# A change to a kernel

A Trainium2 kernel in raw Bass. Each change is traced through the code before it is run; then its result is given, and at the end why.

## The inputs

From the reference program:

~~~python
D_MODEL = 2048
BATCH = 1
SEQ = 256
DEPTH = 1
ATTN_WIDTH = D_MODEL // 2
ATTN_HEAD_DIM = 128
N_ATTN_HEADS = ATTN_WIDTH // ATTN_HEAD_DIM
SSM_WIDTH = D_MODEL - ATTN_WIDTH
SSM_HEAD_DIM = 64
N_SSM_HEADS = SSM_WIDTH // SSM_HEAD_DIM
N_SSM_GROUPS = 2
SSM_HEADS_PER_GROUP = N_SSM_HEADS // N_SSM_GROUPS
D_STATE = 128
SSM_CONV = 4
SSM_CHUNK = 256
SSM_CONV_CH = SSM_WIDTH + 2 * N_SSM_GROUPS * D_STATE
MOBA_BLOCK = 256
MOBA_TOPK = 3
MOBA_Q_CHUNK = 32
REL_BUCKETS = 32
REL_MAX_DIST = 128
FFN_DIM = 5632
FFN_CONV = 3
IN_COLS = 3 * ATTN_WIDTH + 2 * SSM_WIDTH + 2 * N_SSM_GROUPS * D_STATE + N_SSM_HEADS
EPS = 1e-6
GRID_W = 64
MEM_LEN = 256
NA_HEADS = 8
NA_HEAD_DIM = 128
NA_WIDTH = NA_HEADS * NA_HEAD_DIM
NA_ROWS_MAX = 8
NA_COLS = 16
MLA_HEADS = 8
MLA_Q_RANK = 512
MLA_KV_RANK = 256
MLA_NOPE_DIM = 128
MLA_ROPE_DIM = 64
MLA_V_DIM = 128
MLA_QK_DIM = MLA_NOPE_DIM + MLA_ROPE_DIM
MLA_WIDTH = MLA_HEADS * MLA_V_DIM
ROPE_THETA = 10000.0
Q_BLOCK = 128
X_HEADS = 4
def setup_inputs(seed=0):
    out = dict(first_inputs(seed))
    for name, value in second_inputs(seed + 1).items():
        if name != "x":
            out[name + "_2"] = value
    return out
def setup_inputs(seed=0):
    import zlib
    import numpy as np
    out = dict(_drawn_inputs(seed))
    spreads = {}
    factors = {'norm_mix_g': 2.761,
     'conv_ssm_b': 8.0,
     'd_skip': 4.111,
     'ssm_norm_g': 3.47,
     'norm_ffn_g': 3.278,
     'conv_ffn_b': 8.0,
     'ln_mix_2': 2.926,
     'q_norm_2': 8.0,
     'kv_norm_2': 4.916,
     'na_out_norm_2': 5.122,
     'mla_out_norm_2': 5.479,
     'ln_mem_2': 8.0,
     'mem_norm_2': 8.0,
     'ln_ffn_2': 5.037,
     'final_norm_2': 2.789}
    for name, (base, spread) in spreads.items():
        noise = np.random.default_rng([zlib.crc32(name.encode()), seed]).standard_normal(out[name].shape)
        drawn = base * np.exp(spread * noise) if base else spread * noise
        out[name] = __import__('jax').numpy.asarray(drawn.astype(out[name].dtype))
    for name, factor in factors.items():
        out[name] = (out[name] * factor).astype(out[name].dtype)
    return out
~~~

## The kernel

This version passes the check below. Parts that the changes do not touch are left out, as marked.

~~~python
from contextlib import ExitStack
import numpy as np
import concourse.bass as bass
from concourse import mybir
F32 = mybir.dt.float32
F32R = mybir.dt.float32r
I32 = mybir.dt.int32
ALU = mybir.AluOpType
ACT = mybir.ActivationFunctionType
AX_X = mybir.AxisListType.X
P = 128
D = 2048
S = 256
# ... lines 14 to 17 left out
TILE = 2048
HALF = TILE // 2
RAW = 4
SLOTS = 4
HD = 128
NH = 8
XH = 4
STATE_HEADS = 16
REL = 512
GRID = 64
STREAM = [("xk", 16), ("xv", 16), ("xs", 8), ("dt", 1), ("bz", 12), ("qkv", 24), ("wb", 8), ("wa", 8), ("up", 88), ("down", 44),
          ("win2", 32), ("uq", 3), ("ukv", 2), ("wa2", 8), ("wb2", 8), ("xq", 16), ("xo", 16), ("gu", 88),
          ("down2", 44)]
T0, _t = {}, 0
for _name, _n in STREAM:
    T0[_name] = _t
    _t += _n
# ... lines 35 to 42 stand in the diff
    _g += _n
ADA_ORDER = [1, 0, 2, 4, 3, 5]
ADA_PSUM = 7
ADA_RINGS = [(80, [13312, 14336, 8192, 9216]), (112, [13312, 14336, 0, 1024]), (140, [13312, 14336, 10240, 15360]),
             (160, [13312, 14336, 6144, 7168]), (192, [13312, 14336])]
ADA_AT, ADA_TURN, ADA_LAST, ADA_SEM = [], [], [], []
# ... lines 49 to 82 left out
def al_before(name):
    return AL0[name]
def moba_at(u):
    return AL0["moba"] + u if u < 2 else AL0["moba2"] + u - 2
def tmp_before(name):
    return TMP0[name]
K0 = {"mem": 0, "mix": 4, "ffn": 8, "lnmix": 12, "qkv": 20, "lnmem": 22, "lnffn": 26}
# ... lines 90 to 96 stand in the diff
           18: [H0["wa2"] + 3], 19: [H0["wa2"] + 4], 20: [H0["wa2"] + 5, H0["wa2"] + 6],
           **{_i: [H0["wa2"] + _i - 14] for _i in range(21, 32)}}
def ssm_until(h):
# ... lines 100 to 111 left out
def block_program(nc, stream, ada, xT, memT, vecs, consts, onehot, relb, rpb_dram, fin_row, out, rel_small,
                  rel_dram, k_dram, v_dram):
    ctx = ExitStack()
    with ctx:
        def sb(name, shape, dt=F32):
# ... lines 117 to 120 left out
        w_hi = sb("w_hi", [P, SLOTS, HALF], F32R)
        w_lo = sb("w_lo", [P, SLOTS, HALF], F32R)
        res = sb("res", [P, 16, S])
        a_both = sb("a_both", [P, 16, 2, S], F32R)
        a_hi, a_lo = a_both[:, :, 0, :], a_both[:, :, 1, :]
# ... lines 126 to 142 left out
        q_r, k_r = region(0), region(1)
# ... lines 144 to 147 left out
        qx_r, kx_r = region(0, 16), region(2, 16)
# ... lines 149 to 160 left out
        ps = ctx.enter_context(nc.psum_tensor("ps", [P, 8, 512], F32))
        tab_row = stage_v[0:8, 0:REL]
        dt_row = stage_v[0:16, REL:REL + S]
        def xtok(t, lo, n):
            half, at = lo // 512, lo % 512
            return stage_v[:, lo:lo + n] if t == 0 else v_r[:, half, 512 + at:512 + at + n]
        scratch = arena[:, 14336:15360]
        row_a, row_b, row_c = rstd[:, 0:S], rstd[:, S:2 * S], rstd[:, 2 * S:3 * S]
# ... lines 169 to 180 left out
        def over_chunks(row, n):
            return row.unsqueeze(1).broadcast_to([P, n, S])
# ... lines 183 to 203 left out
        hi_ready, lo_ready = sem("hi_ready"), sem("lo_ready")
        half_used = sem("half_used")
        evac = [sem("evac0"), sem("evac1")]
# ... lines 207 to 211 left out
        tmp_ready, ah_ready, al_ready = sem("tmp_ready"), sem("ah_ready"), sem("al_ready")
# ... lines 213 to 246 left out
        def const(name, a=0, b=None):
            width = dict(CONST)[name]
# ... lines 249 to 254 stand in the diff
            return work[:, 2048 + g % 2 * 1024:3072 + g % 2 * 1024].rearrange("p (c t) -> p c t", t=S)
        def acc_tok(G):
# ... lines 257 to 259 left out
        def ada_slot(n):
            at = ADA_AT[n] - 15360
# ... lines 262 to 272 left out
        def _(sp):
            def stream_tile(t, first=False, i=None, step=4):
                if not first:
                    sp.wait_ge(lo_ready, 2 * t - 2 * RAW + 2 if i is None else i * 2 * step + (2 * t - 2 * RAW + 2))
                sp.dma_start(raw[:, t % RAW], stream[t if i is None else i * step + t])\
                  .then_inc(raw_landed[t % RAW], 16)
            def ada_row(n):
# ... lines 280 to 287 left out
                if ADA_AT[n] == 15360 and n < ADA_Q + 4:
                    sp.wait_ge(al_ready, al_before("mix") + 4)
# ... lines 290 to 307 left out
            for t in range(4, T0["up"]):
# ... lines 309 to 313 left out
                if 14 <= t < 18:
                    q = t - 14
                    sp.dma_start(res[:, 4 * q:4 * q + 4, :], xT[:, 4 * q:4 * q + 4, :]).then_inc(s_res[q], 16)
# ... lines 317 to 343 left out
            stream_tiles(T0["win2"] + 6, T0["gu"])
# ... lines 345 to 349 left out
            stream_tiles(T0["gu"] + 6, TILES)
# ... lines 351 to 372 left out
        def _(act):
            def hi(h, base):
# ... lines 375 to 385 left out
            def his(base, n, h=None):
                for i in range(n):
                    hi(h, base + i)
# ... lines 389 to 400 left out
            def operand(name, q, at, free):
                k = tmp_before(name) + q
                act.wait_ge(tmp_ready, k + 1)
                act.wait_ge(half_used, free)
                act.copy(a_hi[:, at:at + 4, :], tmp_of(k)).then_inc(ah_ready, 1)
# ... lines 406 to 509 left out
            hx, hb, hq = H0["xs"], H0["bz"], H0["qkv"]
            def rel_rows(j):
                dst = bass.AP(rel_dram.tensor, 2 * j * P * REL, [[REL, P], [P * REL, 2], [1, REL]])
# ... lines 513 to 542 left out
            def qkv_out(g):
# ... lines 544 to 550 left out
                if g < 4:
                    act.copy(region(0, 16)[:, 4 * g:4 * g + 4, :], acc(G)).then_inc(evac[G % 2], 1)
# ... lines 553 to 555 left out
            def mixs_high(q):
                act.wait_ge(y_scaled, q + 1)
                act.wait_ge(half_used, hq + 46 + 2 * q)
                act.copy(a_hi[:, 8 + 4 * q:12 + 4 * q, :], z_r[:, 4 * q:4 * q + 4, :]).then_inc(ah_ready, 1)
# ... lines 560 to 617 left out
            beside(moba_until(15), H0["wa"])
            def residual_ready(name):
                def wait(q):
# ... lines 621 to 628 stand in the diff
            for q in range(3):
                his(ha + 4 + 4 * q, 4)
                residual_ready("wa")(q)
# ... lines 632 to 642 left out
            act.activation(row_b, ps[:, 4, 0:S], ACT.Ln, scale=1.0 / D, bias=small[:, 36:37]).then_inc(log_ready, 1)
            act.wait_ge(log_ready, 1)
            act.activation(row_a, row_b, ACT.Exp, scale=-0.5).then_inc(root_ready, 1)
            for c in range(16):
                act.wait_ge(fs_ready, c + 1)
                if c == 0:
                    act.wait_ge(half_used, hu)
# ... lines 650 to 652 left out
            def ffn_silu(par, G, i=None):
                act.wait_ge(evac[G % 2], G // 2 + 1 if i is None else i + (G // 2 + 1))
                act.activation(conv[:, par, 0:2, :], conv[:, par, 0:2, :], ACT.Silu).then_inc(silu_ready, 1)
            def hidden_high(name, n):
# ... lines 657 to 662 left out
                act.wait_ge(half_used, H0[name] + (2 * n - 6 if n < 2 else 4 * (n - 1) + late))
                quad, a = n % 11, (n % 2) * 4
                act.copy(a_hi[:, a:a + 4, :], hidden[:, 4 * quad:4 * quad + 4, :]).then_inc(hs_ready, 1)
# ... lines 666 to 678 left out
            def second_sums(name, g, i=None):
                halves = H0[name] + 8 * g + 8
                act.wait_ge(half_used, halves if i is None else i * 16 + halves)
                taken = g - 1 if name == "up" else 22 + g - 3
                if taken > 0:
                    act.wait_ge(two_added, taken if i is None else i * 2 + taken)
                act.copy(low_sums(g), acc_two(g + (name == "gu"))[:, :, 1, :]).then_inc(lc_ready, 1)
# ... lines 686 to 721 left out
            hw2, hu2 = H0["win2"], H0["uq"]
# ... lines 723 to 752 left out
            def side(i):
                if i == 2:
                    act.wait_ge(tmp_ready, t_qkv + 1)
                    act.wait_ge(half_used, hw2 + 58)
                    act.copy(a_hi[:, 8:12, :], ckv_r[:, 0:4, :]).then_inc(ah_ready, 1)
                if i == 3:
                    act.wait_ge(tmp_ready, t_qkv + 2)
                    act.wait_ge(half_used, hw2 + 59)
                    act.copy(a_hi[:, 12:14, :], ckv_r[:, 4:6, :]).then_inc(ah_ready, 1)
# ... lines 762 to 787 left out
            hb2, hx = H0["wb2"], H0["xq"]
            his(hb2 + 5, 2)
            act.wait_ge(r_ready, NORM["mla"])
            act.wait_ge(al_ready, al_before("mla") + 8)
# ... lines 792 to 821 left out
                ins.then_inc(exp_done, 1)
            def copies_x(u):
# ... lines 824 to 830 stand in the diff
                u = 24 + x
# ... lines 832 to 845 stand in the diff
                elif x == 2:
                    xo_high(x, x_out())
                else:
                    act.wait_ge(half_used, hx + 32)
                    act.copy(a_hi[:, 12:14, :], x_out()[:, 0:2, :]).then_inc(ah_ready, 1)
                    act.wait_ge(o_ready, u + 2)
                    act.copy(a_hi[:, 14:16, :], x_out()[:, 2:4, :]).then_inc(ah_ready, 1)
                his(h0 + 9, 2)
            ho, hg = H0["xo"], H0["gu"]
            def ffn_gain(q):
                residual_ready("xo")(q)
                with_gain("lnffn", q, lambda j: col("lnffn_g", 4 * q + j))
            his(ho + 11, 15)
# ... lines 859 to 871 stand in the diff
            his(hg + 4, 2)
            square2(K0["lnffn"] + 2, res_quad(2))
            his(hg + 6, 1)
            square2(K0["lnffn"] + 3, res_quad(3))
            his(hg + 7, 5)
            def gate_silu(par, g, i=None):
                act.wait_ge(gs_ready, g + 1 if i is None else i * 2 + (g + 1))
# ... lines 879 to 912 left out
            def fin2_square(q, t):
                at = 2048 + q % 2 * 1024 + 512 * t
# ... lines 915 to 939 left out
        def _(pe):
            def wait_half(h, i=None, step=0):
                pe.wait_ge(lo_ready, h + 1 if i is None else i * step + (h + 1))
            def half_T(h, out4, c0, first, last, chunks=4, inc=True):
                for k in range(2):
                    for f in range(chunks):
# ... lines 946 to 949 left out
                        pe.matmul(o, w_hi[:, h % SLOTS, w], a_lo[:, c0 + k, :], start=False, stop=False,
                                  skip_group_check=True)
                        mm = pe.matmul(o, w_lo[:, h % SLOTS, w], a_hi[:, c0 + k, :], start=False,
                                       stop=last and k == 1, skip_group_check=True)
                mm.then_inc(half_used, 1)
            def half_two(h, g, c0, first, last, chunks_ready=None, turned=0):
                for k in range(2):
                    if chunks_ready is not None:
                        pe.wait_ge(fl_ready, chunks_ready + k)
                    for f in range(4):
                        w = slice(k * 512 + f * P, k * 512 + (f + 1) * P)
                        o = acc_two(g + turned)[:, f]
                        pe.matmul(o, w_hi[:, h % SLOTS, w], a_both[:, c0 + k], start=first and k == 0,
                                  stop=False, skip_group_check=True)
# ... lines 964 to 969 stand in the diff
                pe.wait_ge(evac[G % 2], n if i is None else i + n)
                for s in range(8):
                    wait_half(h0 + s, i, 16)
                    half_two(h0 + s, g, 2 * s, s == 0, s == 7, turned=int(name == "gu"))
            def half_N(h, out2, c0, first, last, width=512):
# ... lines 975 to 984 left out
                mm.then_inc(half_used, 1)
            def al_quad(k):
                pe.wait_ge(al_ready, k)
            def group(kind, G, h0, al=None, i=None, chunks=4):
                n = G // 2
                pe.wait_ge(evac[G % 2], n if i is None else i + n) if (i is not None or n) else None
                for s in range(8):
                    wait_half(h0 + s, i, 16)
# ... lines 993 to 1011 left out
            def half_of(kind, name, n, per=8, c0=0, al=None):
                g, s = n // per, n % per
                G, h = G0[name] + g, H0[name] + n
                if s == 0:
                    pe.wait_ge(evac[G % 2], G // 2)
                wait_half(h)
                if al is not None and s % 2 == 0:
                    al_quad(al + s // 2 + 1)
                if kind == "T":
                    half_T(h, acc(G), c0 + 2 * s, s == 0, s == per - 1)
                else:
                    half_N(h, acc_tok(G), c0 + 2 * s, s == 0, s == per - 1)
# ... lines 1024 to 1032 left out
            def row_sums(name, *sums_):
                pe.wait_ge(r_ready, NORM[name])
                for o, parts in sums_:
                    for k, r in enumerate(parts):
                        mm = pe.matmul(o, ones[:, :], r, start=k == 0, stop=k == len(parts) - 1,
                                       skip_group_check=True)
# ... lines 1039 to 1068 left out
            groups("T", "xs", 0, 2, al=al_before("mix"))
# ... lines 1070 to 1074 left out
            for k in range(16):
# ... lines 1076 to 1078 left out
                mm = pe.matmul(o, w_lo[:, h % SLOTS, w], a_hi[:, k, :], start=False, stop=k == 15,
                               skip_group_check=True)
# ... lines 1081 to 1230 left out
            for p in range(2):
                for s in range(4):
# ... lines 1233 to 1235 left out
                    for k in range(2):
                        for f in range(2 * p, 2 * p + 2):
                            w = slice(k * 512 + f * P, k * 512 + (f + 1) * P)
                            o, c = acc(G)[:, f, :], 2 * s + k
                            pe.matmul(o, w_hi[:, h % SLOTS, w], a_hi[:, c, :], start=c == 0 and f % 2 == 0, stop=False,
                                      skip_group_check=True)
                            pe.matmul(o, w_hi[:, h % SLOTS, w], a_lo[:, c, :], start=False, stop=False,
                                      skip_group_check=True)
                            mm = pe.matmul(o, w_lo[:, h % SLOTS, w], a_hi[:, c, :], start=False, stop=c == 7,
                                           skip_group_check=True)
# ... lines 1246 to 1254 left out
            for p in range(2):
# ... lines 1256 to 1259 left out
                for j in range(2 * p, 2 * p + 2):
                    mm = pe.matmul(ps[:, 4, 0:S], ones[:, :], sq2(K0["ffn"] + 3)[:, j, :], start=False, stop=j == 3,
                                   skip_group_check=True)
# ... lines 1263 to 1281 left out
            def down(name, hs0):
# ... lines 1283 to 1285 left out
                def step(half, n, i, first, last):
                    par = n % 2
                    base_n = base + 4 * n
                    pe.wait_ge(hl_ready, hs0 + n + 1 if i is None else i * 2 + (hs0 + n + 1))
# ... lines 1290 to 1306 left out
                def last_step(n):
                    pe.wait_ge(hl_ready, hs0 + n + 1)
                    for t in range(2):
                        a = slice(t * P, (t + 1) * P)
                        for s in range(4):
                            h, c0 = base + 4 * n + s, n % 2 * 4 + 2 * (s % 2)
# ... lines 1313 to 1315 left out
                            for k in range(2):
                                w = slice(k * 512, k * 512 + 512)
                                pe.matmul(o, a_hi[:, c0 + k, a], w_hi[:, h % SLOTS, w], start=False, stop=False,
                                          skip_group_check=True)
                                pe.matmul(o, a_lo[:, c0 + k, a], w_hi[:, h % SLOTS, w], start=False, stop=False,
                                          skip_group_check=True)
# ... lines 1322 to 1336 left out
                for half in range(2):
# ... lines 1338 to 1350 left out
                    if apart:
                        step(half, n0 + 9, None, False, False)
                        last_step(n0 + 10)
            down("down", 0)
# ... lines 1355 to 1361 stand in the diff
                if g == 0 and s % 2 == 0:
                    al_quad(al_before("lnmix") + s // 2 + 1)
                c0 = (2 * s + 8) % 16
# ... lines 1365 to 1368 left out
            def rotate(name, G, chunks):
                pe.wait_ge(evac[G % 2], G // 2)
                for j, c in enumerate(chunks):
                    mm = pe.matmul(acc(G)[:, j, :], const("rot"), ckv_r[:, c, :], start=True, stop=True,
                                   skip_group_check=True)
# ... lines 1374 to 1397 left out
            def side(i):
                for h in BESIDE2[i]:
# ... lines 1400 to 1425 left out
                    elif h < H0["wb2"]:
                        mix_half("wa2", "na", h - H0["wa2"], 0)
                    else:
# ... lines 1429 to 1434 stand in the diff
                wait_half(h)
# ... lines 1436 to 1443 stand in the diff
                if u < 23:
                    scores(u + 1)
# ... lines 1446 to 1456 left out
            for n in range(2, 4):
                mix_half("wb2", "mla", n, 8)
            pe.wait_ge(exp_done, 24)
            row_sums("mla", (ps[:, 5, 0:S], [part(0)]))
# ... lines 1461 to 1473 stand in the diff
                        mm = pe.matmul(ps[:, 4, qt * S:(qt + 1) * S], qx_r[:, 4 * x + c, qt * P:(qt + 1) * P],
                                       kx_r[:, 4 * x + c, :], start=c == 0, stop=c == 3, skip_group_check=True)
# ... lines 1476 to 1484 left out
            def values_x(u):
# ... lines 1486 to 1489 left out
                if x == 3:
                    pe.wait_ge(al_ready, al_before("xo") + 3)
# ... lines 1492 to 1551 left out
        def _(dve):
            linked = [0]
            def link(ins):
                linked[0] += 1
                ins.then_inc(dve_step, 1)
            def settle(extra=None):
                dve.wait_ge(dve_step, linked[0] if extra is None else extra + linked[0])
# ... lines 1559 to 1578 left out
            def fold_half(hs, sums):
                s, p = hs // 2, hs % 2
                at = 13312 if hs >= 10 else 12288 if hs == 8 else 11264
# ... lines 1582 to 1587 left out
                dve.tensor_reduce(folded[:, s % 2, 32 * p:32 * p + 32], t.rearrange("p (b i) -> p b i", i=32), AX_X,
                                  ALU.add).then_inc(fold_ready, 1)
# ... lines 1590 to 1594 left out
            def ada_mod(s, bank=7, at=0):
# ... lines 1596 to 1600 left out
                if sl in (1, 4):
                    g = col("mix_g" if sl == 1 else "ffn_g", 0, 16)
                    dve.scalar_tensor_tensor(out=mod[:, s, :], in0=mod[:, s, :], scalar=1.0, in1=g,
                                             op0=ALU.add, op1=ALU.mult).then_inc(mod_scaled, 1)
# ... lines 1605 to 1625 left out
            def add_up(k, dst, n=4):
                dve.wait_ge(sq2_ready, k + 1)
                dve.tensor_reduce(dst, sq2(k, n).rearrange("p c t -> p t c"), AX_X, ALU.add).then_inc(sq2_done, 1)
# ... lines 1629 to 1631 left out
            def low(name, q, at, src):
                dve.wait_ge(ah_ready, al_before(name) + q + 1)
                dve.tensor_tensor(a_lo[:, at:at + 4, :], src, a_hi[:, at:at + 4, :].bitcast(F32),
                                  ALU.subtract).then_inc(al_ready, 1)
            def low_of_ring(name, q, at):
                low(name, q, at, tmp_of(tmp_before(name) + q))
            def res_quad(q):
                return res[:, 4 * q:4 * q + 4, :]
            def token_scaled(name, q, n):
                if q >= 2:
                    dve.wait_ge(al_ready, al_before(name) + q - 1)
                dve.tensor_tensor(tmp_of(tmp_before(name) + q), res_quad(q), over_chunks(row_a, 4), ALU.mult)\
                   .then_inc(xr_ready, 1)
# ... lines 1645 to 1650 stand in the diff
                dve.tensor_copy(small[:, 40 + 4 * i:42 + 4 * i],
                                ps[:, 7, a:a + S].rearrange("p (t n) -> p t n", t=2)[:, :, 0]).then_inc(tok_ready, 1)
                dve.wait_ge(tok_ready, n)
# ... lines 1654 to 1687 left out
            def heads_sum(n, src, dst):
                dve.wait_ge(hsq_ready, n)
                dve.tensor_reduce(dst, src.rearrange("p c t -> p t c"), AX_X, ALU.add).then_inc(r_ready, 1)
            def residual(q, src, halves, signal, gate=None):
                dve.wait_ge(half_used, halves)
                r = res[:, 4 * q:4 * q + 4, :]
                if gate is None:
                    ins = dve.tensor_tensor(r, src, r, ALU.add)
                else:
                    for j in range(4):
                        ins = dve.scalar_tensor_tensor(out=r[:, j, :], in0=src[:, j, :],
                                                       scalar=mod[:, gate, 4 * q + j:4 * q + j + 1],
                                                       in1=r[:, j, :], op0=ALU.mult, op1=ALU.add)
                ins.then_inc(signal, 1)
            def hidden_low(hs0, n):
                dve.wait_ge(hs_ready, hs0 + n + 1)
                quad, a = n % 11, (n % 2) * 4
                dve.tensor_tensor(a_lo[:, a:a + 4, :], hidden[:, 4 * quad:4 * quad + 4, :],
                                  a_hi[:, a:a + 4, :].bitcast(F32), ALU.subtract).then_inc(hl_ready, 1)
# ... lines 1707 to 1793 left out
            hx, hb, hq, hw, ha = H0["xs"], H0["bz"], H0["qkv"], H0["wb"], H0["wa"]
# ... lines 1795 to 2052 left out
            def residual_row(q, src, halves, signal, count, row):
                dve.wait_ge(half_used, halves)
# ... lines 2055 to 2057 left out
                dve.tensor_tensor(res_quad(q), res_quad(q), t, ALU.add).then_inc(signal, 1)
# ... lines 2059 to 2068 left out
            def gated_out(q, halves, signal):
                dve.wait_ge(half_used, halves)
# ... lines 2071 to 2097 left out
            dve.tensor_tensor(row_a, row_b, row_c, ALU.mult).then_inc(row_ready, 1)
            dve.wait_ge(row_ready, 3)
            hw2 = H0["win2"]
            out_rows(ckv_r[:, 0:4, :], win2_group(0), row_a, hw2 + 8)
            dve.wait_ge(fg_ready, 4)
            for q in range(4):
                ins = dve.tensor_tensor(res_quad(q), res_quad(q), over_chunks(row_c, 4), ALU.mult)
            link(ins)
            out_rows(ckv_r[:, 4:7, :], win2_group(1), row_a, hw2 + 16, 3)
            tok_copy(0, 2)
# ... lines 2108 to 2114 stand in the diff
                dve.tensor_tensor(sc, acc(G)[:, 0:chunks, :], over_chunks(const("sin"), chunks), ALU.mult)\
                   .then_inc(evac[G % 2], 1)
                dve.wait_ge(evac[G % 2], G // 2 + 1)
            def turned_by(n, chunks, a, b):
                sc = scratch[:, 0:chunks * S].rearrange("p (c t) -> p c t", t=S)
                x = ckv_r[:, a:b, :]
                link(dve.tensor_tensor(x, x, over_chunks(const("cos"), chunks), ALU.mult))
                settle()
                dve.tensor_tensor(x, x, sc, ALU.add).then_inc(rot_done, 1)
# ... lines 2124 to 2135 stand in the diff
                for t in range(2):
                    ins = dve.tensor_scalar(dst[:, t, :], acc_tok(G)[:, t, :], tok(i, t), None, ALU.mult)
                ins.then_inc(evac[G % 2], 1)
            out_tok(v_r[:, :, 0:512], win2_group(6), 0, hw2 + 56)
            hq2, hk2, ha2, hb2, hx = H0["uq"], H0["ukv"], H0["wa2"], H0["wb2"], H0["xq"]
# ... lines 2141 to 2146 stand in the diff
                if i == 3:
                    dve.wait_ge(ah_ready, al_before("qkv") + 2)
                    dve.tensor_tensor(a_lo[:, 12:14, :], ckv_r[:, 4:6, :], a_hi[:, 12:14, :].bitcast(F32),
# ... lines 2150 to 2156 left out
                if i == 12:
                    out_rows(kn_r[:, 0:4, :], G0["ukv"], row_c, hk2 + 1)
                if i == 13:
                    out_rows(kn_r[:, 4:8, :], G0["ukv"] + 1, row_c, hk2 + 2)
# ... lines 2161 to 2172 stand in the diff
            front(8)
            back(8)
            for u in range(8, 24):
# ... lines 2176 to 2188 left out
                if u == 17:
                    v = ps[:, 6, S:2 * S]
                    dve.wait_ge(al_ready, al_before("na") + 9)
# ... lines 2192 to 2194 left out
            late_low(23)
            heads_sum(24, qn_r, part(0))
            v = ps[:, 5, 0:S]
# ... lines 2198 to 2210 stand in the diff
            add_up(K0["lnmem"] + 3, part(3))
            parts_ready(25)
            means("lnmem", (v1, D))
            root(v1, u1, row_c)
            def xo_low(q, src):
# ... lines 2216 to 2222 stand in the diff
                                       negate=True))
                settle()
                dve.tensor_scalar(neg, neg, 512 ** -0.5, None, ALU.mult).then_inc(max_ready, 1)
# ... lines 2226 to 2230 left out
                    xo_low(x, x_out())
            for p in range(2):
                dve.wait_ge(ah_ready, al_before("xo") + 4 + p)
# ... lines 2234 to 2250 stand in the diff
            parts_ready(29)
            means("lnffn", (v1, D))
            root(v1, u1, row_a)
            dve.engine_nop().then_inc(row_ready, 1)
            hg = H0["gu"]
            def gu_sums(g):
                return acc(G0["gu"] + g) if g < 2 else acc_two(g + 1)[:, :, 0, :]
            def gate_rows(g, i=None):
                if g < 2:
                    dve.wait_ge(half_used, hg + 8 * g + 8)
# ... lines 2261 to 2264 left out
            def swiglu(g, i=None):
                G, base = G0["gu"] + g, 25 + g + 1
                dve.wait_ge(silu_ready, base if i is None else i * 2 + base)
# ... lines 2268 to 2284 left out
            def token_out(q, halves, signal):
                dve.wait_ge(half_used, halves)
# ... lines 2287 to 2293 left out
            def last_out(q, t):
                dve.wait_ge(tok_done, 2 * t + q - 1)
                token_residual(q, t, acc_tok(G0["down2"] + q)).then_inc(last_y, 1)
# ... lines 2297 to 2341 left out
def _tiles(w, cols=512, chunks=4):
    k, n = w.shape
# ... lines 2344 to 2349 stand in the diff
def _pairs(gate, value):
    k = gate.shape[0]
    both = np.stack([gate.reshape(k, -1, 256), value.reshape(k, -1, 256)], axis=2)
    return both.reshape(k, -1)
def _cols(v, width=P):
    return np.asarray(v).reshape(-1, width).T
def _constants():
    p = np.arange(P)
    tri = (p[:, None] <= np.arange(S)[None, :]).astype(np.float32)
    after = (p[:, None] > p[None, :]).astype(np.float32)
# ... lines 2360 to 2363 left out
    rot = np.zeros((P, P), np.float32)
# ... lines 2365 to 2378 left out
def _near(rpb):
# ... lines 2380 to 2384 left out
    row, at = np.broadcast_arrays(7 + r - 2 * qt - q // GRID, np.clip(15 - c + k, 0, 30))
    return np.where(inside, rpb[:, row, at], np.float32(MASKED)).reshape(NH, P, 512)
def _layout(a):
# ... lines 2388 to 2390 left out
    w_in2 = a["w_in_2"][0]
    rope = w_in2[:, 3840:3904]
    w_in2 = np.concatenate([w_in2[:, 3072:3840], rope, rope, rope, rope, w_in2[:, 0:3072]], axis=1)
    uq = a["w_uq_2"][0].reshape(512, NH, 192)
    uq = np.concatenate([uq[:, :, 128:].reshape(512, -1), uq[:, :, 0:128].reshape(512, -1)], axis=1)
    ukv = a["w_ukv_2"][0].reshape(256, NH, 256)
    ukv = np.concatenate([ukv[:, :, 0:128].reshape(256, -1), ukv[:, :, 128:].reshape(256, -1)], axis=1)
    ukv = _tiles(ukv, 512, 2).reshape(2, 2, P, HALF).transpose(0, 2, 1, 3).reshape(2, P, TILE)
    up = a["w_up"][0]
    stream = np.concatenate([
# ... lines 2401 to 2409 stand in the diff
                          ada[:, :, 5].transpose(0, 2, 1, 3).reshape(-1, P, 1024)])
    cw, cb = a["conv_ffn_w"][0], a["conv_ffn_b"][0]
    cfw = _pairs(cw[:, :FF], cw[:, FF:]).reshape(3, 88, P).transpose(2, 1, 0).reshape(P, 264)
    cfb = _cols(_pairs(cb[None, :FF], cb[None, FF:]))
    csw = a["conv_ssm_w"][0].reshape(4, 12, P).transpose(2, 1, 0).reshape(P, 48)
    parts = {"c": _cols(a["c"][0]), "b_ada": _cols(a["b_ada"][0]), "mix_g": _cols(a["norm_mix_g"][0]),
# ... lines 2416 to 2423 left out
             "dtb": np.tile(a["dt_bias"][0], (P, 1)), "alog": np.tile(a["a_log"][0], (P, 1))}
# ... lines 2425 to 2446 left out
~~~

## The check

Each version is built for the chip and then run in the instruction-level simulator with its race detector on. The run must end, and the outputs must be finite and agree with the reference within bounds. A version can fail by a data race, a semaphore race, a deadlock, NaN or inf, wrong values, a read of memory that it has not written, or a refusal by the build. The simulator fills memory that was never written with NaN and refuses most reads of bytes that still belong to an earlier tile. The race detector takes semaphore waits and drains, with what follows from them, as order. Queue order serves between TensorE's matmuls and transposes, except in the row-tile case below; on another engine it does not order a compute instruction's write after an earlier compute instruction's read, whatever the distance. It also counts as data races, when nothing orders them, two engines on one PSUM bank and 32-partition quadrant, reads included; two matmuls from different row tiles of one tiling mode into one bank and quadrant; and two Pool instructions in which different Q7 cores both read or both write the same 16 partitions, the cores being counted from each operand's start partition. A wait on an engine's compute instruction covers its earlier compute instructions. Most reads of SBUF or PSUM bytes last written under another tensor's name are refused, padding included.

## Change 1, to the kernel above

~~~diff
--- before.py
+++ after.py
@@ -35,8 +35,8 @@
 TILES = _t
 H0 = {k: 2 * v for k, v in T0.items()}
 GROUPS = [("msum", 1), ("xk", 4), ("xv", 4), ("xs", 2), ("dt", 1), ("bz", 3), ("qkv", 6), ("wb", 4), ("wa", 4), ("up", 22), ("down", 2),
-          ("wc", 2), ("wq", 1), ("krot", 1), ("wk", 5), ("uq", 3), ("rot", 1), ("ukv", 4), ("wa2", 4),
-          ("wb2", 4), ("xq", 4), ("xo", 4), ("gu", 22), ("down2", 2)]
+          ("wc", 2), ("wq", 2), ("krot", 1), ("wk", 8), ("uq", 3), ("rot", 1), ("ukv", 4), ("wa2", 7),
+          ("wb2", 6), ("xq", 7), ("xo", 7), ("gu", 22), ("down2", 2)]
 G0, _g = {}, 0
 for _name, _n in GROUPS:
     G0[_name] = _g
@@ -90,7 +90,12 @@
 NORM = {_n: _i + 1 for _i, _n in enumerate(["mem", "mix", "mixs", "moba", "ffn", "lnmix", "qkv", "na", "mla",
                                             "lnmem", "lnffn"])}
 def win2_group(g):
-    return G0["wc"] + g if g < 2 else G0["wq"] if g == 2 else G0["wk"] + g - 3
+    return G0["wc"] + g if g < 2 else G0["wk"] + g
+def win2_pair(g, s):
+    return G0["wq"] + s if g == 2 else G0["wk"] + 2 * (g - 3) + s
+WHOLE = {"wa2": 1, "wb2": 2, "xq": 1, "xo": 1}
+def pair_group(name, g, s):
+    return G0[name] + WHOLE[name] + 2 * (g - WHOLE[name]) + s
 BESIDE2 = {**{_i: [H0["win2"] + 56 + _i] for _i in range(8)},
            8: [H0["uq"], H0["uq"] + 1], 9: [H0["uq"] + 2, H0["uq"] + 3], 10: [H0["uq"] + 4, H0["uq"] + 5],
            11: ["rot", H0["ukv"]], **{_i: [H0["ukv"] + _i - 11] for _i in range(12, 18)},
@@ -249,6 +254,8 @@
             return con[:, C0[name] + a:C0[name] + (width if b is None else b)]
         def acc(G):
             return ps[:, 2 * (G % 2):2 * (G % 2) + 2, :].rearrange("p b (c t) -> p (b c) t", t=S)
+        def acc_pair(G):
+            return ps[:, 2 * (G % 2):2 * (G % 2) + 2, :].rearrange("p f (a t) -> p f a t", a=2)
         def acc_two(g):
             return ps[:, 4 * (g % 2):4 * (g % 2) + 4, :].rearrange("p c (a t) -> p c a t", t=S)
         def low_sums(g):
@@ -621,8 +628,9 @@
                     if name in ("down", "down2") and q >= 2:
                         act.wait_ge(evac_b, 2 * (name == "down2") + q - 1)
                     else:
-                        G = G0[name] + q
-                        act.wait_ge(evac[G % 2], G // 2 + 1)
+                        pair = name in WHOLE and q >= WHOLE[name]
+                        for G in [pair_group(name, q, s) for s in range(2)] if pair else [G0[name] + q]:
+                            act.wait_ge(evac[G % 2], G // 2 + 1)
                 return wait
             ha, hu = H0["wa"], H0["up"]
             his(ha + 3, 1)
@@ -824,7 +832,7 @@
                 act.wait_ge(pt_ready, u + 1)
                 act.copy(probT[:, u % 2, :], ps[:, 5, :]).then_inc(pt_copied, 1)
             def xo_high(q, src):
-                act.wait_ge(half_used, hx + 26 + 2 * q)
+                act.wait_ge(half_used, hx + 29 + q)
                 act.copy(a_hi[:, 4 * q:4 * q + 4, :], src).then_inc(ah_ready, 1)
             for x in range(4):
                 h0 = hx + 8 * x + 8
@@ -832,14 +840,14 @@
                 his(h0 + 3, 2)
                 exp_x(u)
                 his(h0 + 5, 1)
+                his(h0 + 6, 2)
+                copies_x(u)
                 if x == 2:
                     act.wait_ge(o_evac, 2)
                     xo_high(0, qx_r[:, 0:4, :])
-                his(h0 + 6, 2)
-                copies_x(u)
+                his(h0 + 8, 1)
                 if x == 2:
                     xo_high(1, qx_r[:, 4:8, :])
-                his(h0 + 8, 1)
                 act.wait_ge(o_ready, u + 1)
                 if x < 2:
                     act.copy(qx_r[:, 4 * x:4 * x + 4, :], x_out()).then_inc(o_evac, 1)
@@ -859,13 +867,13 @@
             for q in range(2):
                 ffn_gain(q)
                 square2(K0["lnffn"] + q, res_quad(q))
-            his(ho + 26, 4)
-            operand("lnffn", 0, 0, ho + 26)
-            his(ho + 30, 2)
-            operand("lnffn", 1, 4, ho + 28)
+            his(ho + 26, 6)
+            operand("lnffn", 0, 0, ho + 29)
+            his(hg, 1)
+            operand("lnffn", 1, 4, ho + 30)
             ffn_gain(2)
-            his(hg, 2)
-            operand("lnffn", 2, 8, ho + 30)
+            his(hg + 1, 1)
+            operand("lnffn", 2, 8, ho + 31)
             his(hg + 2, 2)
             ffn_gain(3)
             operand("lnffn", 3, 12, ho + 32)
@@ -964,6 +972,23 @@
                         mm = pe.matmul(o[:, 0, :], w_lo[:, h % SLOTS, w], a_hi[:, c0 + k, :], start=False,
                                        stop=last and k == 1, skip_group_check=True)
                 mm.then_inc(half_used, 1)
+            def half_pair(h, G, c0, first, last):
+                for k in range(4):
+                    for f in range(2):
+                        w = slice(k * 256 + f * P, k * 256 + (f + 1) * P)
+                        o = acc_pair(G)[:, f]
+                        pe.matmul(o, w_hi[:, h % SLOTS, w], a_both[:, c0 + k], start=first and k == 0,
+                                  stop=False, skip_group_check=True)
+                        mm = pe.matmul(o[:, 0, :], w_lo[:, h % SLOTS, w], a_hi[:, c0 + k, :], start=False,
+                                       stop=last and k == 3, skip_group_check=True)
+                mm.then_inc(half_used, 1)
+            def in_pairs(name, n, per, at=0):
+                g, s = n // per, n % per * 2 // per
+                G, h, step = pair_group(name, g, s), H0[name] + n, n % (per // 2)
+                if step == 0:
+                    pe.wait_ge(evac[G % 2], G // 2)
+                wait_half(h)
+                half_pair(h, G, at + 4 * step, step == 0, step == per // 2 - 1)
             def group_two(name, g, i=None):
                 G, h0 = G0[name] + g, H0[name] + 8 * g
                 n = G // 2
@@ -1355,7 +1380,15 @@
             four, four2 = [part(k) for k in range(4)], [part2(k) for k in range(4)]
             def win2_half(n):
                 g, s = n // 8, n % 8
-                G, h = win2_group(g), H0["win2"] + n
+                h = H0["win2"] + n
+                if 2 <= g < 6:
+                    G = win2_pair(g, s // 4)
+                    if s % 4 == 0:
+                        pe.wait_ge(evac[G % 2], G // 2)
+                    wait_half(h)
+                    half_pair(h, G, (4 * s + 8) % 16, s % 4 == 0, s % 4 == 3)
+                    return
+                G = win2_group(g)
                 if s == 0:
                     pe.wait_ge(evac[G % 2], G // 2)
                 wait_half(h)
@@ -1429,6 +1462,9 @@
                         mix_half("wb2", "mla", h - H0["wb2"], 8)
             def mix_half(name, heads, n, c0):
                 g, s = n // 4, n % 4
+                if g >= WHOLE[name]:
+                    in_pairs(name, n, 4, c0)
+                    return
                 G, h = G0[name] + g, H0[name] + n
                 if s == 0:
                     pe.wait_ge(evac[G % 2], G // 2)
@@ -1436,8 +1472,9 @@
                 if g == 0:
                     al_quad(al_before(heads) + 2 * s + 2)
                 half_T(h, acc(G), c0 + 2 * s, s == 0, s == 3)
-            G = win2_group(5)
-            pe.wait_ge(evac[G % 2], G // 2 + 1)
+            for s in range(2):
+                G = win2_pair(5, s)
+                pe.wait_ge(evac[G % 2], G // 2 + 1)
             pe.wait_ge(tok_ready, 3)
             scores(8)
             for u in range(8, 24):
@@ -1461,13 +1498,19 @@
             for n in range(4, 16):
                 mix_half("wb2", "mla", n, 8)
             def xq_half(n):
-                half_of("T", "xq", n, al=al_before("lnmem") if n < 8 else None)
+                if n < 8:
+                    half_of("T", "xq", n, al=al_before("lnmem"))
+                else:
+                    in_pairs("xq", n, 8)
             def xo_half(n):
-                half_of("T", "xo", n, al=al_before("xo") if n < 8 else None)
+                if n < 8:
+                    half_of("T", "xo", n, al=al_before("xo"))
+                else:
+                    in_pairs("xo", n, 8)
             def scores_x(u):
                 x = u - 24
-                G = G0["xq"] + x
-                pe.wait_ge(evac[G % 2], G // 2 + 1)
+                for G in [G0["xq"]] if x == 0 else [pair_group("xq", x, s) for s in range(2)]:
+                    pe.wait_ge(evac[G % 2], G // 2 + 1)
                 pe.wait_ge(exp_done, u)
                 for qt in range(2):
                     for c in range(4):
@@ -1645,6 +1688,25 @@
             def out_rows(dst, G, row, halves, n=4):
                 dve.wait_ge(half_used, halves)
                 dve.tensor_tensor(dst, acc(G)[:, 0:n, :], over_chunks(row, n), ALU.mult).then_inc(evac[G % 2], 1)
+            def pair_rows(dst, G, row, halves):
+                dve.wait_ge(half_used, halves)
+                hi, lo = acc_pair(G)[:, :, 0, :], acc_pair(G)[:, :, 1, :]
+                link(dve.tensor_tensor(dst, hi, over_chunks(row, 2), ALU.mult))
+                link(dve.tensor_tensor(lo, lo, over_chunks(row, 2), ALU.mult))
+                settle()
+                dve.tensor_tensor(dst, lo, dst, ALU.add).then_inc(evac[G % 2], 1)
+            def pair_residual(q, s, G, halves, row=None):
+                dve.wait_ge(half_used, halves)
+                hi, lo = acc_pair(G)[:, :, 0, :], acc_pair(G)[:, :, 1, :]
+                r = res[:, 4 * q + 2 * s:4 * q + 2 * s + 2, :]
+                if row is not None:
+                    link(dve.tensor_tensor(hi, hi, over_chunks(row, 2), ALU.mult))
+                    link(dve.tensor_tensor(lo, lo, over_chunks(row, 2), ALU.mult))
+                    settle()
+                link(dve.tensor_tensor(r, hi, r, ALU.add))
+                settle()
+                dve.tensor_tensor(r, lo, r, ALU.add).then_inc(evac[G % 2], 1)
+                dve.wait_ge(evac[G % 2], G // 2 + 1)
             def tok_copy(i, n):
                 dve.wait_ge(tok_ps, n)
                 a = S if i or n == 1 else 0
@@ -2108,7 +2170,10 @@
             add_up(K0["qkv"], part(0))
             add_up(K0["qkv"] + 1, part(1), n=2)
             parts_ready(21)
-            out_rows(q_r[:, 0:4, :], win2_group(2), row_a, hw2 + 24)
+            def win2_out(dst, g):
+                for s in range(2):
+                    pair_rows(dst[:, 2 * s:2 * s + 2, :], win2_pair(g, s), row_a, hw2 + 8 * g + 4 * s + 4)
+            win2_out(q_r[:, 0:4, :], 2)
             def rotated(n, G, chunks):
                 sc = scratch[:, 0:chunks * S].rearrange("p (c t) -> p c t", t=S)
                 dve.wait_ge(rot_ready, n)
@@ -2124,12 +2189,12 @@
                 dve.wait_ge(rot_done, n)
             rotated(1, G0["krot"], 1)
             turned_by(1, 1, 6, 7)
-            out_rows(q_r[:, 4:8, :], win2_group(3), row_a, hw2 + 32)
+            win2_out(q_r[:, 4:8, :], 3)
             means("qkv", (ps[:, 6, 0:S], 512), (ps[:, 6, S:2 * S], 256))
             root(ps[:, 6, :], ps[:, 5, :], rstd[:, S:3 * S])
             dve.engine_nop().then_inc(row_ready, 1)
-            out_rows(k_r[:, 0:4, :], win2_group(4), row_a, hw2 + 40)
-            out_rows(k_r[:, 4:8, :], win2_group(5), row_a, hw2 + 48)
+            win2_out(k_r[:, 0:4, :], 4)
+            win2_out(k_r[:, 4:8, :], 5)
             tok_copy(1, 3)
             def out_tok(dst, G, i, halves):
                 dve.wait_ge(half_used, halves)
@@ -2141,6 +2206,8 @@
             def mix_out(name, g, row):
                 G = G0[name] + g
                 residual_row(g, acc(G), H0[name] + 4 * g + 4, evac[G % 2], G // 2 + 1, row)
+            def mix_pair(name, g, s, row):
+                pair_residual(g, s, pair_group(name, g, s), H0[name] + 4 * g + 2 * s + 2, row)
             def side(i):
                 if i == 2:
                     low("qkv", 0, 8, ckv_r[:, 0:4, :])
@@ -2161,12 +2228,9 @@
                     turned_by(2, 4, 0, 4)
                 if i == 20:
                     mix_out("wa2", 0, row_a)
-                if i == 22:
-                    mix_out("wa2", 1, row_a)
-                if i == 26:
-                    mix_out("wa2", 2, row_a)
-                if i == 30:
-                    mix_out("wa2", 3, row_a)
+                if i in (21, 22, 24, 26, 28, 30):
+                    j = (21, 22, 24, 26, 28, 30).index(i)
+                    mix_pair("wa2", 1 + j // 2, j % 2, row_a)
             def late_low(u):
                 h = u - 8
                 head_low(u, h, head_gain(h), al_before("na") + h + 1)
@@ -2198,13 +2262,15 @@
             means("mla", (v, 1024))
             root(v, ps[:, 5, S:2 * S], row_b)
             mix_out("wb2", 0, row_b)
+            mix_out("wb2", 1, row_b)
             low_of_ring("lnmem", 0, 0)
             add_up(K0["lnmem"], part(0))
-            mix_out("wb2", 1, row_b)
+            mix_pair("wb2", 2, 0, row_b)
             low_of_ring("lnmem", 1, 4)
+            mix_pair("wb2", 2, 1, row_b)
             add_up(K0["lnmem"] + 1, part(1))
-            mix_out("wb2", 2, row_b)
-            mix_out("wb2", 3, row_b)
+            mix_pair("wb2", 3, 0, row_b)
+            mix_pair("wb2", 3, 1, row_b)
             low_of_ring("lnmem", 2, 8)
             low_of_ring("lnmem", 3, 12)
             add_up(K0["lnmem"] + 2, part(2))
@@ -2216,7 +2282,12 @@
                 low("xo", q, 4 * q, src)
             for x in range(4):
                 u = 24 + x
-                out_rows(qx_r[:, 4 * x:4 * x + 4, :], G0["xq"] + x, row_c, hx + 8 * x + 8)
+                if x == 0:
+                    out_rows(qx_r[:, 0:4, :], G0["xq"], row_c, hx + 8)
+                else:
+                    for s in range(2):
+                        pair_rows(qx_r[:, 4 * x + 2 * s:4 * x + 2 * s + 2, :], pair_group("xq", x, s), row_c,
+                                  hx + 8 * x + 4 * s + 4)
                 dve.wait_ge(s_ready, u + 1)
                 neg = small[:, 4 * (u % 2):4 * (u % 2) + 2]
                 link(dve.tensor_reduce(neg, ps[:, 4, :].rearrange("p (q k) -> p q k", q=2), AX_X, ALU.max,
@@ -2234,17 +2305,20 @@
                 dve.tensor_tensor(a_lo[:, 12 + 2 * p:14 + 2 * p, :], x_out()[:, 2 * p:2 * p + 2, :],
                                   a_hi[:, 12 + 2 * p:14 + 2 * p, :].bitcast(F32), ALU.subtract).then_inc(al_ready, 1)
             ho = H0["xo"]
-            for q in range(2):
-                G = G0["xo"] + q
-                residual(q, acc(G), ho + 8 * q + 8, evac[G % 2])
+            G = G0["xo"]
+            residual(0, acc(G), ho + 8, evac[G % 2])
+            def xo_pair(q, s):
+                pair_residual(q, s, pair_group("xo", q, s), ho + 8 * q + 4 * s + 4)
+            xo_pair(1, 0)
+            xo_pair(1, 1)
             for q in range(2):
                 add_up(K0["lnffn"] + q, part(q))
-            G = G0["xo"] + 2
-            residual(2, acc(G), ho + 24, evac[G % 2])
+            xo_pair(2, 0)
+            xo_pair(2, 1)
+            xo_pair(3, 0)
             for q in range(3):
                 low_of_ring("lnffn", q, 4 * q)
-            G = G0["xo"] + 3
-            residual(3, acc(G), ho + 32, evac[G % 2])
+            xo_pair(3, 1)
             low_of_ring("lnffn", 3, 12)
             add_up(K0["lnffn"] + 2, part(2))
             add_up(K0["lnffn"] + 3, part(3))
@@ -2344,6 +2418,10 @@
     w = w.reshape(k // (P * chunks), chunks, P, n // cols, cols)
     return w.transpose(3, 0, 2, 1, 4).reshape(-1, P, chunks * cols)
 DOWN_ORDER = [0, 2, 1, 3] + list(range(4, 44))
+def _in_pairs(w, first=0, last=None):
+    w = [w[:, 512 * g:512 * g + 512] for g in range(w.shape[1] // 512)]
+    last = len(w) if last is None else last
+    return np.concatenate([_tiles(c, 256, 8) if first <= g < last else _tiles(c) for g, c in enumerate(w)])
 def _down_tiles(w):
     w = w.reshape(11, 4, P, 2, 2, 512)
     return w.transpose(3, 0, 4, 2, 1, 5).reshape(-1, P, TILE)
@@ -2401,9 +2479,9 @@
         _tiles(a["w_xk_2"][0]), _tiles(a["w_xv_2"][0]), _tiles(w_in[:, 3072:4096]), dt[None],
         _tiles(np.concatenate([w_in[:, 5120:5632], w_in[:, 4096:5120]], axis=1)), _tiles(w_in[:, 0:3072]),
         _tiles(a["w_out"][0][1024:]), _tiles(a["w_out"][0][:1024]), _tiles(_pairs(up[:, :FF], up[:, FF:])), _down_tiles(a["w_down"][0])[DOWN_ORDER],
-        _tiles(w_in2), _tiles(uq), ukv, _tiles(a["w_out_2"][0][:1024]),
-        _tiles(a["w_out_2"][0][1024:]), _tiles(a["w_xq_2"][0]),
-        _tiles(a["w_xo_2"][0]), _tiles(_pairs(a["w_gate_2"][0], a["w_up_2"][0])),
+        _in_pairs(w_in2, 2, 6), _tiles(uq), ukv, _in_pairs(a["w_out_2"][0][:1024], WHOLE["wa2"]),
+        _in_pairs(a["w_out_2"][0][1024:], WHOLE["wb2"]), _in_pairs(a["w_xq_2"][0], WHOLE["xq"]),
+        _in_pairs(a["w_xo_2"][0], WHOLE["xo"]), _tiles(_pairs(a["w_gate_2"][0], a["w_up_2"][0])),
         _down_tiles(a["w_down_2"][0])])
     ada = a["w_ada"][0].reshape(16, P, 6, 2, 1024)[:, :, ADA_ORDER]
     ada = np.concatenate([ada[:, :, :5].transpose(2, 3, 0, 1, 4).reshape(-1, P, 1024),
~~~

### Trace

1. Hunks, in order:
 - `GROUPS`: wq 1→2, wk 5→8, wa2 4→7, wb2 4→6, xq and xo 4→7.
 - `win2_group`, `win2_pair`, `WHOLE`, `pair_group`: group indices.
 - `acc_pair`: banks 2(G%2) and 2(G%2)+1, each holding 256 high and 256 low sums.
 - `residual_ready`: waits for both pairs.
 - ACT `xo_high` and lnffn `operand` thresholds on `half_used`; `his` calls move.
 - PE `half_pair`, `in_pairs`, `win2_half`, `mix_half`, xq and xo halves; waits before `scores(8)` and in `scores_x`.
 - DVE `pair_rows`, `pair_residual`, and their call sites.
 - `_in_pairs`: weight tile layout.

2. Group numbers. Before wc the sum is 1+4+4+2+1+3+6+4+4+22+2 = 53. After: wc 53–54, wq 55–56, krot 57, wk 58–65, uq 66–68, rot 69, ukv 70–73, wa2 74–80, wb2 81–86, xq 87–93, xo 94–100, gu 101, down2 123. `win2_pair(3..5, s)` gives 58–63 and `win2_group(6), (7)` give 64 and 65, so wk's 8 are used exactly. For wa2, `1 + 2*(g-1) + s` spans 1..6; for wb2, `2 + 2*(g-2) + s` spans 2..5. The counts agree with the constants.

3. Parity of gu flips from 86 (even) to 101 (odd). Does `acc_two(g + 1)` still fit? g=0 now uses banks 2–3, g=1 banks 0–1, g=2 banks 4–7, g=3 (G=104) banks 0–3. G=103 waits evac[1] ≥ 51 (group 101 out) and G=104 waits evac[0] ≥ 52 (group 102 out); PE issues in order, so both are free. The group two before down2's first is still g=20. Later printed uses address through `G0[...]`. Lines of `down` and `acc_tok` are left out.

4. Weight layout. `_tiles(c, 256, 8)` on a K×512 slice gives, per 256 columns, K/1024 tiles of 8 chunks × 256; a half holds 4 chunks. `w = slice(k * 256 + f * P, ...)` with k<4, f<2 reads exactly that. Tile counts stay: win2 has 2 tiles per pair, 4 per group; wa2 1 per pair, 2 per group.

5. Operand chunks. The old rule for win2 is K chunk c against a[(c+8)%16]. New: s=0,1,2,3 gives `(4*s+8)%16` = 8, 12, 0, 4, and s=4 gives 8 again. In `in_pairs` with per=8, n=13: g=1, s=1, step=1, a chunk 4. With per=4, n=15: g=3, s=1, step=1, chunk at+4, last set. Right values follow.

6. PSUM flags. `start=first and k == 0` spans [2,256] = 512 fp32, one bank, and clears it; the next `o[:, 0, :]` matmul adds to the high half alone. Each bank has a single group, so the rule in the Trainium skill's PSUM page, that `first_mm` clears a whole bank's bits per quadrant, does no harm.

7. DVE pairs. `pair_rows` has one PSUM input per instruction (hi with row, lo with row, lo with dst); the skill's PSUM page allows at most one, and 4-byte writes are legal. Is dst read before its write lands? `link` counts both products and `settle()` waits. `pair_residual` settles between its two writes of r and waits `evac` at the end. PE reuses the banks only after that same increment.

8. Evacuation thresholds. `hw2 + 8 * g + 4 * s + 4`, `H0[name] + 4 * g + 2 * s + 2`, `ho + 8 * q + 4 * s + 4` each name the pair's last half.

9. krot: `rotate` now waits evac[1] ≥ 28 (group 55) rather than evac[0] ≥ 28 (group 54, which writes ckv_r chunk 6). Is that chunk ordered? DVE issues `out_rows(ckv_r[:, 4:7, :], ...)` earlier than group 55's evacuation, and a wait on an engine's compute instruction covers its earlier compute instructions. Group 59, at half 28, needs krot evacuated, so krot must be issued before it; its PE position is left out. Likewise half 40 (G=62) needs (4,0) out, which follows `means("qkv", ...)`; the row sums' position on PE is left out.

10. wa2 beside attention. DVE at i=21 needs halves 4–5 (PE i=19, 20); i=22 needs 6–7 (20, 21); i=30 needs 14–15 (28, 29). PE: half 6 at i=20 opens G=76, needing 74 out (DVE i=20, whose halves ended at PE i=18); half 8 at i=22 needs 75 (DVE 21); half 14 at i=28 needs 78 (DVE 26). Only i=20 meets its own index, and DVE's wait there looks two sides back. No cycle is visible.

11. wb2. Half 10 opens G=84 and needs 82 out: `mix_out("wb2", 1, row_b)` now stands before `low_of_ring("lnmem", 0, 0)`, so it does not wait for ACT's lnmem work. Half 12 (G=85) needs pair (2,0), after `add_up(K0["lnmem"], ...)`, as the old half 12 needed `mix_out` 1 after the same `add_up`. Half 14 needs (2,1), now behind `low_of_ring("lnmem", 1, 4)`; ACT's order there is left out.

12. lnmem operand 2 goes to chunks 8–11, last read by half 14 now instead of half 13. A threshold of at least hb2+15 is needed; that ACT line is left out and unchanged, and its value cannot be assumed. Quads 0 and 1 use chunks 0–7, last read by wa2, before any wb2 residual.

13. xq to xo. The last pair's halves 28..31 read chunks 0–3, 4–7, 8–11, 12–15. `hx + 29 + q` matches each, and hx+32 serves chunks 12–15. At x=2 ACT has converted through half 31 and run `copies_x` before waiting for half 28, so PE lacks neither weights nor `probT`. `xo_high(1, ...)` follows half 32's conversion, which itself needs only half 28 used.

14. `scores_x` waits on both pair evacuations; DVE does them first in its iteration x. Half 8(x+1)+4 needs (x,1), produced there before the softmax of x. No circle.

15. xo to lnffn. Frees ho+29, +30, +31, +32 match halves 28–31. ACT: `his(ho + 26, 6)` ends with half 31, needing half 27 used. DVE: pairs (2,0), (2,1), (3,0), then lows 0–2. Half 28 (G=100) needs 98 out, done before the lows. Half 32's conversion needs half 28; hg+1 needs 29. `ffn_gain(2)` needs (2,1) and presumably low 0; low 2 needs operand 2, free at half 30. Then (3,1) goes out and `ffn_gain(3)` follows. No cycle closes.

16. Residual order: `residual_ready` waits both pair counts before ACT reads a quad of res. `add_up(K0["lnffn"] + q, ...)` needs squares of quads 0 and 1, behind `his(ho + 11, 15)`, whose half 25 needs half 21 used and so group 96 out; `xo_pair(1, 1)` stands earlier.

17. Forecast: no printed line shows a fault. The riskiest new accesses are the a_hi overwrites beside four-chunk halves; `act.wait_ge(half_used, hx + 29 + q)` and the lnffn thresholds close the printed ones. Residual doubt lies in the unseen lnmem threshold (a race) and the unseen krot and row-sum positions (a deadlock). A pass is the likelier result.

Verdict before the run: it passes the check (chance of passing: 64 in 100).

### Result

The version passed the check.

## Why change 1 passed

A near version failed with a data race:

~~~text
RaceCondition: Single-core race (core 0)
READ(a_both) without proper synchronization with prior op WRITE(a_both) which is Activation instruction #1063, but this READ is only synchronized with Activation instructions through #1059.
Prior Instruction I-3224 : ACT TensorCopy wait:S[half_used]>=582 out=[dt.float32r@a_both_set:[[8192, 128], [512, 4], [1, 256]]] in=[dt.float32@arena_set:[[15360, 128], [1, 1024]]]  update:S[ah_ready]++1
[cut]
~~~

From that version to this one:

~~~diff
--- before.py
+++ after.py
@@ -833,5 +833,5 @@
                 act.copy(probT[:, u % 2, :], ps[:, 5, :]).then_inc(pt_copied, 1)
             def xo_high(q, src):
-                act.wait_ge(half_used, hx + 26 + 2 * q)
+                act.wait_ge(half_used, hx + 29 + q)
                 act.copy(a_hi[:, 4 * q:4 * q + 4, :], src).then_inc(ah_ready, 1)
             for x in range(4):
@@ -841,12 +841,12 @@
                 exp_x(u)
                 his(h0 + 5, 1)
+                his(h0 + 6, 2)
+                copies_x(u)
                 if x == 2:
                     act.wait_ge(o_evac, 2)
                     xo_high(0, qx_r[:, 0:4, :])
-                his(h0 + 6, 2)
-                copies_x(u)
+                his(h0 + 8, 1)
                 if x == 2:
                     xo_high(1, qx_r[:, 4:8, :])
-                his(h0 + 8, 1)
                 act.wait_ge(o_ready, u + 1)
                 if x < 2:
@@ -868,11 +868,11 @@
                 ffn_gain(q)
                 square2(K0["lnffn"] + q, res_quad(q))
-            his(ho + 26, 4)
-            operand("lnffn", 0, 0, ho + 26)
-            his(ho + 30, 2)
-            operand("lnffn", 1, 4, ho + 28)
+            his(ho + 26, 6)
+            operand("lnffn", 0, 0, ho + 29)
+            his(hg, 1)
+            operand("lnffn", 1, 4, ho + 30)
             ffn_gain(2)
-            his(hg, 2)
-            operand("lnffn", 2, 8, ho + 30)
+            his(hg + 1, 1)
+            operand("lnffn", 2, 8, ho + 31)
             his(hg + 2, 2)
             ffn_gain(3)
@@ -2316,8 +2316,7 @@
             xo_pair(2, 0)
             xo_pair(2, 1)
-            for q in range(2):
+            xo_pair(3, 0)
+            for q in range(3):
                 low_of_ring("lnffn", q, 4 * q)
-            xo_pair(3, 0)
-            low_of_ring("lnffn", 2, 8)
             xo_pair(3, 1)
             low_of_ring("lnffn", 3, 12)
~~~

The riskiest place is the refill of `a_hi` for the next product. With four chunks per half, the last pair of xq is halves 28 to 31, reading chunks 0–3, 4–7, 8–11 and 12–15. Chunks 0–3 are therefore free only at `half_used` hx+29, not after half 25 as with two chunks per half. `act.wait_ge(half_used, hx + 29 + q)` gives 29, 30, 31 for q = 0, 1, 2, which matches.

The near version kept `hx + 26 + 2 * q`. H0["xq"] is 556, so its q = 0 wait is 582, the number in the message. The blamed ACT copy is thus `xo_high(0, qx_r[:, 0:4, :])`. At 582 halves 0 to 25 are done, and half 28 has still to read chunks 0–3. The reader, likely that half's matmul, was ordered after Activation only through #1059, and the write is #1063.

The rule behind the message: a read of bytes another engine writes needs a wait covering that write, unless the write itself waits for that read. Here no wait before the read can help, since half 28 needs the old operand. The Trainium skill's overview likewise calls unsynchronised concurrent access a real hazard.

The lnffn frees had the same flaw (`ho + 26`, `ho + 28`, `ho + 30`); they are now `ho + 29`, `ho + 30`, `ho + 31`. That they would race is not run.

The trace in hindsight. The forecast was right. Step 13 decided it: `hx + 29 + q` set against halves 28 to 30, with hx+32 for chunks 12–15. Step 15 did the same for lnffn at ho+29 to ho+32. Recounted, the group numbers (gu 101, down2 123), the beside-attention schedule and the evacuation counts hold. In the simulator the pass settles the doubts of steps 9, 11 and 12, which rested on left-out lines: the krot and row-sum positions, ACT's order at the second lnmem quad, and the lnmem operand's wait. Step 15's "presumably low 0" was a guess about a left-out wait. None of this settles anything about the chip.

To carry over. When a matmul half is recut to read more operand chunks, recompute for each chunk which half reads it last, and check every refill's `half_used` threshold against that, at each following product.
